# A change to a kernel

A Trainium2 kernel in Tile. Each change is traced through the code before it is run; then its result is given, and at the end why.

## The inputs

From the reference program:

~~~python
D_MODEL = 1024
BATCH = 1
SEQ = 256
DEPTH = 1
HEAD_DIM = 64
N_HEADS_MOBA = 8
N_HEADS_SB = 8
D_MOBA = N_HEADS_MOBA * HEAD_DIM
D_SB = N_HEADS_SB * HEAD_DIM
MOBA_BLOCK = 256
MOBA_TOP_K = 3
Q_CHUNK = 128
ROPE_THETA = 500000.0
ROPE_DIM = HEAD_DIM // 4
D_FF = 2816
FFN_RES = 0.5
EPS = 1e-6
D_IN = 3 * D_MOBA + 3 * D_SB + 2 * D_MODEL
NEG = -1e30
DEPTH_2 = 2
CHUNK = 64
N_MEM = 256
A_GROUPS = 4
A_GROUP_DIM = 128
A_WIDTH = A_GROUPS * A_GROUP_DIM
A_BLOCK = 128
FOX_HEADS = 8
FOX_HEAD_DIM = 64
FOX_WIDTH = FOX_HEADS * FOX_HEAD_DIM
Q_BLOCK = 128
POOL_WINDOWS = (2, 4, 8, 16)
POOL_GROUP_DIM = 128
POOL_WIDTH = len(POOL_WINDOWS) * POOL_GROUP_DIM
CONV_WIDTH = 512
CONV_K = 3
MIX_WIDTH = 1024
EVEN_IN = 2 * A_WIDTH + 3 * FOX_WIDTH + FOX_HEADS
ODD_IN = POOL_WIDTH + 3 * CONV_WIDTH
XA_HEADS = 4
XA_HEAD_DIM = 128
XA_WIDTH = XA_HEADS * XA_HEAD_DIM
D_FF_2 = -(-(8 * D_MODEL) // (3 * 256)) * 256
N_EVEN = (DEPTH_2 + 1) // 2
N_ODD = DEPTH_2 // 2
def setup_inputs(seed=0):
    out = dict(first_inputs(seed))
    for name, value in second_inputs(seed + 1).items():
        if name != "x":
            out[name + "_2"] = value
    return out
def setup_inputs(seed=0):
    import zlib
    import numpy as np
    out = dict(_drawn_inputs(seed))
    spreads = {}
    factors = {'b_gate': 8.0,
     'g_xa_2': 8.0,
     'g_mem_2': 5.558,
     'xa_gq_2': 8.0,
     'xa_gk_2': 8.0,
     'e_g_qn_2': 5.912,
     'e_g_kn_2': 5.207,
     'o_s_pool_2': 2.95}
    for name, (base, spread) in spreads.items():
        noise = np.random.default_rng([zlib.crc32(name.encode()), seed]).standard_normal(out[name].shape)
        drawn = base * np.exp(spread * noise) if base else spread * noise
        out[name] = __import__('jax').numpy.asarray(drawn.astype(out[name].dtype))
    for name, factor in factors.items():
        out[name] = (out[name] * factor).astype(out[name].dtype)
    return out
~~~

## The kernel

This version passes the check below. Parts that the changes do not touch are left out, as marked.

~~~python
import heapq
import math
from contextlib import ExitStack
import numpy as np
import concourse.bass as bass
import concourse.tile as tile
from concourse import mybir
from concourse._compat import with_exitstack
F32 = mybir.dt.float32
F32R = mybir.dt.float32r
I32 = mybir.dt.int32
AF = mybir.ActivationFunctionType
ALU = mybir.AluOpType
AX = mybir.AxisListType
NEG = -(2.0 ** 100)
EPS = 1e-6
NR, NH, NS, NX = 3, 5, 18, 6
OFF, NSPL, OFFM = 100, 4, 50
NWARM, D_HOLD = 16, 4500.0
P_SB, P_MO, P_FX = 5000.0, 5200.0, 2800.0
D_NORM, D_MEM, D_SB1, D_SB2, D_ROPE, D_SM1, D_SM2, D_FIN = 3400.0, 8000.0, 3600.0, 2200.0, 3500.0, 3200.0, 1600.0, 2000.0
D_GV, P_GV = 6500.0, 1500.0
D_CU1, D_N2, D_N1, D_V, D_FF, D_GM2, D_SC, D_GM, P_MEM = 2000.0, 4200.0, 3000.0, 1800.0, 3500.0, 4000.0, 1.0, 8000.0, 1000.0
D_KC, D_QC, D_AUG, D_U1, D_U2, D_CUM = 5000.0, 5500.0, 6000.0, 5000.0, 1400.0, 3000.0
SW = 528
VEC_ROWS = {}
# ... lines 27 to 31 left out
NVEC = _r
C_ID, C_MN, C_MT, C_GE, C_LE, C_ONE, C_FR, NCST = 0, 128, 384, 640, 768, 896, 1024, 1032
C_B0, C_B1, C_BX, NBAND = 0, 512, 1024, 1088
TRACE = None
CUR = ['']
def _constants():
    i = np.arange(128)
    c = np.zeros((128, NCST), np.float32)
    c[:, C_ID:C_ID + 128] = np.eye(128)
    for r in range(2):
        c[:, C_MN + r * 128:C_MN + (r + 1) * 128] = np.where(i[None, :] > i[:, None], NEG, 0.0)
        c[:, C_MT + r * 128:C_MT + (r + 1) * 128] = np.where(i[:, None] >= i[None, :], NEG, 0.0)
    c[:, C_GE:C_GE + 128] = i[:, None] >= i[None, :]
    c[:, C_LE:C_LE + 128] = i[:, None] <= i[None, :]
    c[:, C_ONE:C_ONE + 128] = 1.0
    c[:, C_FR:C_FR + 8] = (np.float32(500000.0) ** (-np.arange(8, dtype=np.float32) * np.float32(2.0) / np.float32(16)))[None]
    return c
def _bands():
    i = np.arange(128)
    c = np.zeros((128, NBAND), np.float32)
    s, t = i[:, None], i[None, :]
    for g, w in enumerate((2, 4, 8, 16)):
        inside = (s <= t) & (s > t - w)
        cnt = np.minimum(t + 1, w)
        c[:, C_B0 + g * 128:C_B0 + (g + 1) * 128] = inside / cnt - (s == t)
        c[:, C_B1 + g * 128:C_B1 + (g + 1) * 128] = inside / float(w) - (s == t)
        tt = np.arange(16)[None, :] + 128
        c[:, C_BX + g * 16:C_BX + (g + 1) * 16] = (s > tt - w) / float(w)
    return c
@with_exitstack
def tile_net(ctx: ExitStack, tc: tile.TileContext, I: dict, out: bass.AP):
    nc = tc.nc
    act, dve, pool, pe = nc.scalar, nc.vector, nc.gpsimd, nc.tensor
    cst = ctx.enter_context(tc.tile_pool(name="cst", bufs=1))
    wrp = ctx.enter_context(tc.tile_pool(name="wr", bufs=NR))
    whp = ctx.enter_context(tc.tile_pool(name="wh", bufs=NH))
    xp = ctx.enter_context(tc.tile_pool(name="xp", bufs=NX))
    slp = ctx.enter_context(tc.tile_pool(name="sl", bufs=NS))
    smp = ctx.enter_context(tc.tile_pool(name="sm", bufs=24))
    psb = ctx.enter_context(tc.tile_pool(name="psb", bufs=5, space=bass.MemoryType.PSUM))
    psz = ctx.enter_context(tc.tile_pool(name="psz", bufs=3, space=bass.MemoryType.PSUM))
    def S(name="s"):
        return slp.tile([128, SW], F32, tag="s", name=name)
    def SR(name="r"):
        t = slp.tile([128, SW], F32, tag="s", name=name)
        return t.bitcast(F32R)[:, 0:512].rearrange("p (a t) -> p a t", a=2)
    def X4(name="x4"):
        return xp.tile([128, 4, 2, 256], F32R, tag="x", name=name)
    def sm(name="m"):
        return smp.tile([128, 16], F32, tag="m", name=name)
    def PS(name="b"):
        return psb.tile([128, 512], F32, tag="b", name=name)
    def PZ(name="z"):
        return psz.tile([128, 512], F32, tag="z", name=name)
    clock, seq, events = [0.0], [0], []
    def at(delay, fn):
        seq[0] += 1
        heapq.heappush(events, (clock[0] + delay, seq[0], fn))
    def fire():
        due, _, fn = heapq.heappop(events)
        clock[0] = max(clock[0], due)
        fn()
    def poll():
        while events and events[0][0] <= clock[0]:
            fire()
    def co(gen, delay=0.0):
        tok = [False]
        def step():
            try:
                d = next(gen)
            except StopIteration:
                tok[0] = True
                return
            at(d, step)
        if delay:
            at(delay, step)
        else:
            step()
        return tok
    def need(*toks):
        for t in toks:
            while not t[0]:
                fire()
    def mm(o, l, r, start=True, stop=True):
        n = 1
        for d in r.shape[1:]:
            n *= d
        clock[0] += n / 2.4 * (1 if n >= 256 and r.dtype == F32R else 4)
        i = pe.matmul(o, l, r, start=start, stop=stop)
        if TRACE is not None:
            import sys as _s
            f = _s._getframe(1)
            TRACE[i.ins.name] = (f.f_code.co_name, f.f_lineno, CUR[0])
    def tbs(tb):
        return slice(tb * 128, tb * 128 + 128)
    ctx.enter_context(tc.manual_schedule(engines={mybir.EngineType.PE}))
    def XF(name="xf"):
        return xp.tile([128, 2048], F32, tag="x", name=name)
    plan = []
    def plan_cols(key, w, cols, kb=8):
        n = 2048 // kb
        for c in cols:
            plan.append((key, w[:, c * n:(c + 1) * n].rearrange("(k p) c -> p k c", p=128), kb))
    def plan_rows(key, w, order=None):
        for r in order or range(w.shape[0] // 256):
            plan.append((key, w[r * 256:(r + 1) * 256, :].rearrange("(k p) c -> p k c", p=128), 2))
    def plan_ffn(key, wg, wu, wd):
        for p in range(11):
            plan_cols(key + "g", wg, [p])
            plan_cols(key + "u", wu, [p])
        plan_rows(key + "d", wd)
    EORDER = [2, 3, 0, 1]
# ... lines 144 to 154 left out
    for l in range(2):
        if l == 0:
# ... lines 157 to 162 left out
            plan_rows("ewout", I["e_w_out_2"][0], EORDER)
        else:
            w = I["o_w_in_2"][0]
            plan_cols("zc", w, [0, 1])
# ... lines 167 to 175 left out
        plan_ffn(f"s{l}", I["w_gate_2"][l], I["w_up_2"][l], I["w_down_2"][l])
    st = {"load": 0, "split": 0, "get": 0, "done": 0}
    raw, split = {}, {}
    def load_next():
        i = st["load"]
        if i >= len(plan):
            return
        st["load"] += 1
        key, ap, kb = plan[i]
        t = wrp.tile([128, 2048], F32, tag="w", name=f"w_{key}{i}")
        d = t.rearrange("p (k c) -> p k c", k=kb)
        if i:
            nc.sync.dma_start(d, ap)
        else:
            nc.sync.dma_start(d[:, 0:4, :], ap[:, 0:4, :])
            nc.sync.dma_start(x[1], xin[1])
            nc.sync.dma_start(d[:, 4:8, :], ap[:, 4:8, :])
        raw[i] = t
    def split_next():
        i = st["split"]
        if i >= len(plan):
            return
        st["split"] += 1
        key, ap, kb = plan[i]
        t = raw.pop(i)
        hl = whp.tile([128, 2, 2048], F32R, tag="h", name=f"h_{key}{i}")
# ... lines 202 to 204 left out
        for c in range(NSPL):
            s = slice(c * (2048 // NSPL), (c + 1) * (2048 // NSPL))
            act.activation(hi[:, s], t[:, s], AF.Copy)
            dve.tensor_sub(lo[:, s], t[:, s], hi[:, s].bitcast(F32))
        tc.cur_priority = p0
        split[i] = (hi.rearrange("p (k c) -> p k c", k=kb), lo.rearrange("p (k c) -> p k c", k=kb))
    def get(key):
        i = st["get"]
        assert plan[i][0] == key, (plan[i][0], key)
        while st["split"] <= i:
            fire()
        st["get"] += 1
        CUR[0] = f"{key}{i}"
        return split.pop(i)
    def done(n=1):
        for _ in range(n):
            st["done"] += 1
            while st["split"] < min(st["done"] + NH, st["load"]):
                split_next()
                load_next()
    def mm_ws(o, W, jj, aT, m=128):
        hi, lo = W
        nk = hi.shape[1]
        cs = slice(jj * m, jj * m + m)
        for k in range(nk):
            xh, xl = aT(k)[:, 0, :], aT(k)[:, 1, :]
            mm(o, hi[:, k, cs], xh, k == 0, False)
            mm(o, hi[:, k, cs], xl, False, False)
            mm(o, lo[:, k, cs], xh, False, k == nk - 1)
            poll()
    def mm_nat(o, W, aT, tb):
        hi, lo = W
        nk = hi.shape[1]
        for k in range(nk):
            xh, xl = aT(k)[:, 0, tbs(tb)], aT(k)[:, 1, tbs(tb)]
            mm(o, xh, hi[:, k, :], k == 0, False)
            mm(o, xh, lo[:, k, :], False, False)
            mm(o, xl, hi[:, k, :], False, k == nk - 1)
            poll()
    def mm_rows(acc, W, kk, a, tb, n, first, last):
        hi, lo = W
        ah, al = a[:, 0, tbs(tb)], a[:, 1, tbs(tb)]
        ns = slice(n * 512, (n + 1) * 512)
        mm(acc, ah, hi[:, kk, ns], first, False)
        mm(acc, ah, lo[:, kk, ns], False, False)
        mm(acc, al, hi[:, kk, ns], False, last)
        poll()
    def nat_skew(key, aT, toks):
        W = [get(key), get(key)]
        bk = [PS("pn"), PS("pn")]
        for tb in range(2):
            need(toks[tb])
            for i in range(2):
                mm_nat(bk[tb][:, i * 256:(i + 1) * 256], W[i], aT, tb)
            if tb == 1:
                done(2)
            yield bk[tb]
    def nat_piece(key, aT):
        W = get(key)
        bk = PS("pn")
        for tb in range(2):
            mm_nat(bk[:, tb * 256:(tb + 1) * 256], W, aT, tb)
        done()
        return bk
    def ws_piece(key, aT):
        W = get(key)
        bk = PS("pw")
        for jj in range(2):
            mm_ws(bk[:, jj * 256:jj * 256 + 256], W, jj, aT)
        done()
        return bk
    def tail(W, aT, accs, started, coef, post, atoks=None):
        n = len(W)
        toks = []
        order = [(h, i) for i in range(n) for h in range(2)] if atoks else [(h, i) for h in range(2) for i in range(n)]
        for tb in range(2):
            for h, i in order:
                if atoks:
                    need(atoks[tb][i])
                for kk in range(2):
                    mm_rows(accs[tb][h], W[i], kk, aT(2 * i + kk), tb, h, not started and i == 0 and kk == 0,
                            i == n - 1 and kk == 1)
                if i == n - 1:
                    s = slice(h * 512, (h + 1) * 512)
                    with tc.high_priority():
                        if coef == 1.0:
                            dve.tensor_add(x[tb][:, s], accs[tb][h], x[tb][:, s])
                        else:
                            dve.scalar_tensor_tensor(x[tb][:, s], accs[tb][h], coef, x[tb][:, s], ALU.mult, ALU.add)
            toks.append(co(post(tb)))
        nxt["tok"] = toks
        if "stt" in nxt:
            a, b = nxt["sqr"], nxt["stt"]
            def held():
                with tc.issue_after(a.ins), tc.issue_after(b.ins):
                    done(n)
            at(D_HOLD, held)
        else:
            done(n)
    def out_proj(key, n, aT, post, atoks=None, mid=()):
        accs = [[PS("acc"), PS("acc")] for _ in range(2)]
        W = [get(key), get(key)]
        if n == 4:
            for tb in range(2):
                for i in range(2):
                    for kk in range(2):
                        for h in range(2):
                            mm_rows(accs[tb][h], W[i], kk, aT(2 * i + kk), tb, h, i == 0 and kk == 0, False)
                    if tb == 1:
                        done()
            need(*mid)
            W = [get(key), get(key)]
            tail(W, lambda k: aT(4 + k), accs, True, 1.0, post)
        else:
            tail(W, aT, accs, False, 1.0, post, atoks)
    x = [cst.tile([128, 1024], F32, name=f"x{tb}") for tb in range(2)]
    xin = I["x"].rearrange("o (b p) d -> (o b) p d", p=128)
    act.preload_act_table_set("silu_and_others")
    ck = cst.tile([128, NCST], F32, name="ck")
    for i in range(2):
        nc.sync.dma_start(x[0][:, i * 512:(i + 1) * 512], xin[0][:, i * 512:(i + 1) * 512])
    nc.sync.dma_start(ck[:, 0:128], I["cst"][:, 0:128])
    def bcast(dst, src, n):
        nc.sync.dma_start(dst, src.rearrange("(o n) -> o n", o=1).broadcast_to([128, n]))
    def gains(src):
        g = [S("g")[:, 0:512], S("g")[:, 0:512]]
        for i in range(2):
            bcast(g[i], src[i * 512:(i + 1) * 512], 512)
        return g
    g1 = gains(I["ffn1_norm"][0])
    for _ in range(NR):
        load_next()
    vec = cst.tile([128, NVEC], F32, name="vec")
    pos_i = cst.tile([128, 2], I32, name="pos_i")
    def late_loads():
        nc.sync.dma_start(ck[:, 128:NCST], I["cst"][:, 128:NCST])
        nc.sync.dma_start(vec, I["vec"])
        nc.gpsimd.dma_start(pos_i, I["positions"].rearrange("o (b p) -> (o p) b", p=128))
    ident = ck[:, C_ID:C_ID + 128]
    cr = cst.tile([128, 640], F32R, name="cr")
    mhalf = cst.tile([128, 16], F32, name="mhalf")
    dve.memset(mhalf, -0.5)
    def col(name, i=0):
        r, c = VEC_ROWS[name]
        return vec[:, r + i:r + i + 1]
    def transposes(t, srcs, rows=128):
        clock[0] += 107.0 * len(srcs)
        for i, a in enumerate(srcs):
            pe.transpose(t[0:rows, i * 128:(i + 1) * 128], a, ident)
    def row_rstd(halves, junk):
        ss, v, r = sm("ss"), sm("v"), sm("rs")
        for i in range(2):
            nxt["sqr"] = act.activation(junk[i], halves[i], AF.Square, accum_out=ss[:, i:i + 1])
        dve.tensor_scalar(v[:, 0:1], ss[:, 0:1], 1.0 / 1024, EPS, ALU.mult, ALU.add)
        dve.scalar_tensor_tensor(v[:, 1:2], ss[:, 1:2], 1.0 / 1024, v[:, 0:1], ALU.mult, ALU.add)
        pool.tensor_tensor(r[:, 0:1], v[:, 1:2], mhalf[:, 0:1], ALU.pow)
        return r[:, 0:1]
    warm = cst.tile([128, 128], F32, name="warm")
    dve.memset(warm, 0.0)
    wps = PZ("warm")
    for _ in range(NWARM):
        pe.matmul(wps[:, 0:128], warm, warm, start=True, stop=True)
    def halves_of(t):
        return [t[:, 0:512], t[:, 512:1024]]
    def split_to(hi, lo, src, scale=None):
        if scale is None:
            act.activation(hi, src, AF.Copy)
            dve.tensor_sub(lo, src, hi.bitcast(F32))
        else:
            act.activation(hi, src, AF.Copy, scale=scale)
            dve.scalar_tensor_tensor(lo, src, scale, hi.bitcast(F32), ALU.mult, ALU.subtract)
    def blocks(t, a=4):
        return t.rearrange("p (k t) -> p k t", k=a)
    def norm_T(src, g, dst, tb, r=None, lat=None):
        xs = [S("xs")[:, 0:512], S("xs")[:, 0:512]]
        with tc.high_priority():
            if r is None:
                r = row_rstd(src, xs)
            for i in range(2):
                nxt["stt"] = dve.scalar_tensor_tensor(xs[i], src[i], r, g[i], ALU.mult, ALU.mult)
        yield lat or D_NORM
        for i in range(2):
            with tc.high_priority():
                t = PZ("t")
                transposes(t, [xs[i][:, tbs(k)] for k in range(4)])
                split_to(dst[i][:, :, 0, tbs(tb)], dst[i][:, :, 1, tbs(tb)], blocks(t))
            yield 100
    def kview(tiles):
        return lambda k: tiles[k // 4][:, k % 4]
    nxt = {}
    def norm_post(src):
        g = gains(src)
        def post(tb):
            if tb == 0:
                nxt["xT"] = [X4("xT"), X4("xT")]
            return norm_T(halves_of(x[tb]), g, nxt["xT"], tb)
        return post
    def ffn(key, coef, mk_post):
        aT = kview(nxt["xT"])
        hx = [X4("hT"), X4("hT")]
        hs = {}
        def hT(j):
            return hx[j // 4][:, j % 4] if j < 8 else hs[j]
        W = [get(key + "g"), get(key + "u")]
        toks, ftok = nxt["tok"], []
        def first(bk, tb):
            a = S("a")
            act.activation(a[:, 0:256], bk[:, 0:256], AF.Silu)
            dve.tensor_tensor(a[:, 256:512], a[:, 0:256], bk[:, 256:512], ALU.mult)
            yield D_FF
            t = PZ("t")
            transposes(t, [a[:, 256:384], a[:, 384:512]])
            split_to(hx[0][:, 0:2, 0, tbs(tb)], hx[0][:, 0:2, 1, tbs(tb)], blocks(t[:, 0:256], 2))
        bks = [PS("gu"), PS("gu")]
        for a, tb in ((0, 0), (0, 1), (1, 0), (1, 1)) if key == "f1" else ((0, 0), (1, 0), (0, 1), (1, 1)):
            need(toks[tb])
            mm_nat(bks[tb][:, a * 256:(a + 1) * 256], W[a], aT, tb)
            if a == 1:
                ftok.append(co(first(bks[tb], tb)))
        done(2)
        for p in range(1, 11):
            W = [get(key + "g"), get(key + "u")]
            for jj in range(2):
                j = 2 * p + jj
                bk = PS("gu")
                for i in range(2):
                    mm_ws(bk[:, i * 256:(i + 1) * 256], W[i], jj, aT)
                a = S("a")
                act.activation(a[:, 0:256], bk[:, 0:256], AF.Silu)
                dve.tensor_tensor(a[:, 256:512], a[:, 0:256], bk[:, 256:512], ALU.mult)
                if j >= 8:
                    hs[j] = SR("hT")
                split_to(hT(j)[:, 0, :], hT(j)[:, 1, :], a[:, 256:512])
            done(2)
        need(*ftok)
        acc = [[PS("acc"), PS("acc")] for _ in range(2)]
        for p in range(8):
            W = get(key + "d")
            for kk in range(2):
                for tb in range(2):
                    for n in range(2):
                        mm_rows(acc[tb][n], W, kk, hT(2 * p + kk), tb, n, p == 0 and kk == 0, False)
            done()
            if p == 4:
                post = mk_post()
        W = [get(key + "d") for _ in range(3)]
        tail(W, lambda k: hT(16 + k), acc, True, coef, post)
    nxt["xT"] = [X4("xT"), X4("xT")]
    nxt["tok"] = [co(norm_T(halves_of(x[0]), g1, nxt["xT"], 0, None, 1.0))]
    h0 = nxt["sqr"], nxt["stt"]
    nxt["tok"].append(co(norm_T(halves_of(x[1]), g1, nxt["xT"], 1, None, D_N1)))
    with tc.issue_after(h0[0].ins), tc.issue_after(h0[1].ins):
        split_next()
    load_next()
    with tc.issue_after(nxt["sqr"].ins), tc.issue_after(nxt["stt"].ins):
        split_next()
    load_next()
    for _ in range(NH - 2):
        split_next()
        load_next()
    at(10000.0, late_loads)
    ffn("f1", 0.5, lambda: norm_post(I["mix_norm"][0]))
    dve.tensor_copy(cr, ck[:, 0:640])
    identR, mnR, mtR = cr[:, 0:128], cr[:, C_MN:C_MN + 256], cr[:, C_MT:C_MT + 256]
    cc = cst.tile([128, 2, 4, 16], F32, name="cc")
    sn = cst.tile([128, 2, 4, 16], F32, name="sn")
    hb = cst.tile([128, 16], F32, name="hb")
    def tables():
        pf = sm("pf")
        dve.tensor_copy(pf[:, 0:2], pos_i)
        c1 = 6.28125
        rest = 2 * math.pi - c1
        c2 = float((np.array([rest], np.float32).view(np.uint32) & np.uint32(0xFFFFF000)).view(np.float32)[0])
        c3 = float(np.float32(rest - c2))
        pi_f = float(np.nextafter(np.float32(math.pi), np.float32(0)))
        for tb in range(2):
            an, kf, r, s2 = sm("an")[:, 0:8], sm("kf")[:, 0:8], sm("r")[:, 0:8], sm("s2")
            dve.tensor_scalar(an, ck[:, C_FR:C_FR + 8], pf[:, tb:tb + 1], None, ALU.mult)
            dve.tensor_scalar(kf, an, 1.0 / (2 * math.pi), None, ALU.mult)
            dve.tensor_scalar(kf, kf, 12582912.0, None, ALU.add)
            dve.tensor_scalar(kf, kf, -12582912.0, None, ALU.add)
            dve.scalar_tensor_tensor(r, kf, -c1, an, ALU.mult, ALU.add)
            dve.scalar_tensor_tensor(r, kf, -c2, r, ALU.mult, ALU.add)
            dve.scalar_tensor_tensor(r, kf, -c3, r, ALU.mult, ALU.add)
            dve.tensor_scalar(r, r, pi_f, -pi_f, ALU.min, ALU.max)
            act.activation(s2[:, 0:8], r, AF.Sin, scale=0.5)
            act.activation(s2[:, 8:16], r, AF.Sin)
            dve.tensor_tensor(s2[:, 0:8], s2[:, 0:8], s2[:, 0:8], ALU.mult)
            for h in range(4):
                for o in (0, 8):
                    dve.tensor_scalar(cc[:, tb, h, o:o + 8], s2[:, 0:8], -2.0, 1.0, ALU.mult, ALU.add)
                    dve.tensor_scalar(sn[:, tb, h, o:o + 8], s2[:, 8:16], 1.0 if o else -1.0, None, ALU.mult)
        r0 = VEC_ROWS["b_gate"][0]
        dve.tensor_scalar(hb, vec[:, r0:r0 + 16], 0.5, None, ALU.mult)
    tables()
    aT = kview(nxt["xT"])
    def to_yT(src, yT, tb):
        t = PZ("t")
        transposes(t, [src[:, tbs(k)] for k in range(4)])
        split_to(yT[:, :, 0, tbs(tb)], yT[:, :, 1, tbs(tb)], blocks(t))
    def after(toks, gen):
        while not all(t[0] for t in toks):
            yield 300.0
        yield from gen
    def pair(t, pr):
        return t[pr // 2][:, (pr % 2) * 256:(pr % 2) * 256 + 256]
    vb = [S("vb"), S("vb")]
    for tb, bk in enumerate(nat_skew("sbv", aT, nxt["tok"])):
        act.activation(vb[tb][:, 0:512], bk, AF.Copy)
    qb, kb_ = [S("qb"), S("qb")], [S("kb"), S("kb")]
    for dst, sc in ((qb, 0.125), (kb_, 1.0)):
        for p in range(2):
            bk = ws_piece("sbqk", aT)
            last = act.activation(dst[p][:, 0:512], bk, AF.Copy, scale=sc)
    def sb_head(h, ob):
        pr, r = h // 2, (h % 2) * 64
        q, k = pair(qb, pr)[r:r + 64], pair(kb_, pr)[r:r + 64]
        z = PZ("z")
        mm(z[:, 0:256], identR, mtR, True, False)
        mm(z[:, 0:128], k[:, 0:128], q[:, 0:128], False, False)
        mm(z[:, 128:256], k[:, 128:256], q[:, 128:256], False, True)
        mm(z[:, 256:384], k[:, 0:128], q[:, 128:256])
        zs, a = S("zs")[:, 0:384], S("a")[:, 0:384]
        act.activation(a, z[:, 0:384], AF.Abs)
        dve.tensor_copy(zs, z[:, 0:384])
        act.activation(a, a, AF.Exp, scale=-1.0)
        act.activation(a, a, AF.Ln, bias=1.0)
        dve.scalar_tensor_tensor(a, zs, 0.0, a, ALU.max, ALU.add)
        yield D_SB1
        c = PZ("c")
        ge, one = ck[:, C_GE:C_GE + 128], ck[:, C_ONE:C_ONE + 128]
        mm(c[:, 0:256], ge, a[:, 0:256])
        mm(c[:, 256:384], ge, a[:, 256:384], True, False)
        mm(c[:, 256:384], one, a[:, 128:256], False, True)
        dve.tensor_sub(zs, zs, c[:, 0:384])
        act.activation(zs, zs, AF.Exp)
        yield D_SB2
        hs = slice(h * 64, h * 64 + 64)
        mm(ob[0][:, hs], zs[:, 0:128], vb[0][:, hs])
        mm(ob[1][:, hs], zs[:, 256:384], vb[0][:, hs], True, False)
        mm(ob[1][:, hs], zs[:, 128:256], vb[1][:, hs], False, True)
    ybT = X4("ybT")
    def sb_finish(ob):
        ys = [S("yn")[:, 0:512] for _ in range(2)]
        for tb in range(2):
            act.activation(ys[tb], ob[tb], AF.Copy)
        yield 1500.0
        for tb in range(2):
            to_yT(ys[tb], ybT, tb)
    with tc.issue_after(last.ins):
        act.preload_act_table_set("natural_log_exp_and_others")
    ob = [PS("ob"), PS("ob")]
    sbt = [co(sb_head(h, ob), 1200.0 + P_SB * h) for h in range(8)]
    sbt.append(co(after(list(sbt), sb_finish(ob))))
    def rope_T(bk, dst):
        qr = S("qr")[:, 0:512]
        act.activation(qr, bk, AF.Copy)
        b3, q3 = bk.rearrange("p (h d) -> p h d", d=64), qr.rearrange("p (h d) -> p h d", d=64)
        t1 = S("rt")
        ta = t1[:, 0:128].rearrange("p (h d) -> p h d", d=16)
        tb_ = t1[:, 128:256].rearrange("p (h d) -> p h d", d=16)
        c_, s_ = cc.rearrange("p b h d -> p (b h) d"), sn.rearrange("p b h d -> p (b h) d")
        dve.tensor_tensor(ta, b3[:, :, 0:16], c_, ALU.mult)
        dve.tensor_tensor(tb_[:, :, 0:8], b3[:, :, 8:16], s_[:, :, 0:8], ALU.mult)
        dve.tensor_tensor(tb_[:, :, 8:16], b3[:, :, 0:8], s_[:, :, 8:16], ALU.mult)
        dve.tensor_add(q3[:, :, 0:16], ta, tb_)
        yield D_ROPE
        t = PZ("t")
        transposes(t, [qr[:, tb * 256 + pr * 128:tb * 256 + pr * 128 + 128] for pr in range(2) for tb in range(2)])
        act.activation(dst[:, 0:512], t, AF.Copy)
    qa, ka = [S("qa"), S("qa")], [S("ka"), S("ka")]
    rtok = []
    for dst in (qa, ka):
        for p in range(2):
            rtok.append(co(rope_T(nat_piece("moba", aT), dst[p])))
    va = [S("va")[:, 0:512].rearrange("p (b c) -> p b c", b=2) for _ in range(2)]
    for p in range(2):
        act.activation(va[p].rearrange("p b c -> p (b c)"), nat_piece("moba", aT), AF.Copy)
    def softmax_head(h, q, k, v, scale, sums, ob):
        z = PZ("z")
        mm(z[:, 0:256], identR, mnR, True, False)
        mm(z[:, 0:128], q[:, 0:128], k[:, 0:128], False, False)
        mm(z[:, 128:256], q[:, 128:256], k[:, 128:256], False, True)
        mm(z[:, 256:384], q[:, 128:256], k[:, 0:128])
        m = sm("mx")
# ... lines 590 to 600 left out
        pt = S("pt")
        act.activation(pt[:, 0:384], t[:, 0:384], AF.Copy)
        yield D_SM2
        hs = slice(h * 64, h * 64 + 64)
        mm(ob[0][:, hs], pt[:, 0:128], v(h, 0))
        mm(ob[1][:, hs], pt[:, 256:384], v(h, 0), True, False)
        mm(ob[1][:, hs], pt[:, 128:256], v(h, 1), False, True)
    def softmax_finish(sums, yT, ob):
        rc = sm("rc")
        dve.reciprocal(rc, sums)
        ys = [S("yn")[:, 0:512] for _ in range(2)]
        for tb in range(2):
            dve.tensor_tensor(ys[tb].rearrange("p (h d) -> p h d", d=64),
                              ob[tb].rearrange("p (h d) -> p h d", d=64),
                              rc[:, tb * 8:tb * 8 + 8].rearrange("p (h o) -> p h o", o=1).to_broadcast([128, 8, 64]),
                              ALU.mult)
        yield D_FIN
        for tb in range(2):
            to_yT(ys[tb], yT, tb)
    yaT = X4("yaT")
    sums = sm("sums")
    ob = [PS("ob"), PS("ob")]
    def moba(h):
        r = (h % 2) * 64
        return softmax_head(h, pair(qa, h // 2)[r:r + 64], pair(ka, h // 2)[r:r + 64],
                            lambda h, tb: va[h // 4][:, tb, (h % 4) * 64:(h % 4) * 64 + 64], 0.125, sums, ob)
    need(*sbt[:8])
    need(*rtok)
    mt = [co(moba(h), 1.0 + P_MO * h) for h in range(8)]
    mt.append(co(after(list(mt), softmax_finish(sums, yaT, ob))))
    gx = [XF("gt"), XF("gt")]
    gt = [gx[p // 4][:, (p % 4) * 512:(p % 4) * 512 + 512] for p in range(8)]
# ... lines 633 to 640 left out
    for c in range(2):
        W = [get("bra"), get("brb")]
        for jj in range(4):
            j = c * 4 + jj
            bk = PS("br")
            mm_ws(bk[:, 0:256], W[0], jj, lambda k: yaT[:, k])
            mm_ws(bk[:, 256:512], W[1], jj, lambda k: ybT[:, k])
            a = S("ma")
            o = (j % 2) * 256
            dve.scalar_tensor_tensor(a[:, 0:256], gt[j // 2][:, o:o + 256], 1.0, bk[:, 0:256], ALU.add, ALU.mult)
            dve.scalar_tensor_tensor(a[:, 256:512], gt[4 + j // 2][:, o:o + 256], 1.0, bk[:, 256:512], ALU.add, ALU.mult)
            dve.tensor_add(a[:, 0:256], a[:, 0:256], a[:, 256:512])
            split_to(mT[c][:, jj, 0, :], mT[c][:, jj, 1, :], a[:, 0:256], 0.5)
        done(2)
    out_proj("wout", 4, kview(mT), norm_post(I["ffn2_norm"][0]))
    def mk_post_first():
        fg = gains(I["final_norm"])
        gm = gains(I["g_mix_2"][0])
        def post(tb):
# ... lines 660 to 665 left out
            with tc.high_priority():
# ... lines 667 to 674 left out
                dve.scalar_tensor_tensor(v[:, 1:2], ss[:, 3:4], 1.0 / 1024, v[:, 4:5], ALU.mult, ALU.add)
                pool.tensor_tensor(r[:, 0:2], v[:, 0:2], mhalf[:, 0:2], ALU.pow)
            gen = norm_T(xg, gm, nxt["xT"], tb, r[:, 1:2], D_N2)
            yield next(gen)
# ... lines 679 to 684 left out
    def mem_T(l):
# ... lines 686 to 688 left out
        for mb in range(2):
            ms = [S("ms")[:, 0:512], S("ms")[:, 0:512]]
            for i in range(2):
                nc.sync.dma_start(ms[i], mr[mb][:, i * 512:(i + 1) * 512])
            msl.append(ms)
        def scale(mb):
            p0 = tc.cur_priority
            tc.cur_priority = p0 + OFFM
            j = S("j")[:, 0:512]
            r = row_rstd(msl[mb], [j, j])
            for i in range(2):
                dve.scalar_tensor_tensor(msl[mb][i], msl[mb][i], r, g[i], ALU.mult, ALU.mult)
            tc.cur_priority = p0
        def turn(mb, dst):
            for i in range(2):
                t = PZ("t")
                transposes(t, [msl[mb][i][:, tbs(k)] for k in range(4)])
                split_to(dst[i][:, :, 0, tbs(mb)], dst[i][:, :, 1, tbs(mb)], blocks(t))
                yield P_MEM
        def go():
            dst = [X4("mT"), X4("mT")]
            nxt["mtok"] = [co(turn(mb, dst), 1.0 + 2 * P_MEM * mb) for mb in range(2)]
            nxt["mT"] = kview(dst)
        return scale, go
    def head_norm(src, dst, nh, hd):
        sq = S("sq")[:, 0:512]
        nxt["sq"] = act.activation(sq, src, AF.Square)
        ss, v, r = sm("ss")[:, 0:nh], sm("v")[:, 0:nh], sm("rs")[:, 0:nh]
        dve.reduce_sum(ss, sq.rearrange("p (h d) -> p h d", d=hd), axis=AX.X)
        dve.tensor_scalar(v, ss, 1.0 / hd, EPS, ALU.mult, ALU.add)
        pool.tensor_tensor(r, v, mhalf[:, 0:nh], ALU.pow)
        dve.tensor_tensor(dst, src.rearrange("p (h d) -> p h d", d=hd),
                          r.rearrange("p (h o) -> p h o", o=1).to_broadcast([128, nh, hd]), ALU.mult)
    def xattn(l, mk_post):
# ... lines 723 to 728 left out
        def k_chain(p, bk):
            n = S("xn")[:, 0:512]
            head_norm(bk, n.rearrange("p (h d) -> p h d", d=128), 4, 128)
            yield D_KC
            t = PZ("t")
            transposes(t, [n[:, (mb * 2 + i) * 128:(mb * 2 + i + 1) * 128] for i in range(2) for mb in range(2)])
            act.activation(kT[p][:, 0:512], t, AF.Copy, scale=gk)
            yield 900.0
        def q_chain(tb, bk):
            n = S("xn")[:, 0:512]
            head_norm(bk, n.rearrange("p (h d) -> p h d", d=128), 4, 128)
            yield D_QC
            t = PZ("t")
            transposes(t, [n[:, tbs(k)] for k in range(4)])
            for i in range(2):
                d3 = blocks(qT[i][:, 0:512], 2)[:, :, tbs(tb)]
                act.activation(d3, blocks(t[:, i * 256:(i + 1) * 256], 2), AF.Copy, scale=gq)
            yield 1000.0
# ... lines 747 to 750 left out
        for tb, bk in enumerate(nat_skew("xq", aT, xtok)):
# ... lines 752 to 797 left out
    def even():
# ... lines 799 to 803 left out
        wfl = wfs[:, 64:128].rearrange("p (k c) -> p k c", c=8)
        split_to(wfh, wfl, wf)
        bsb = S("bsb")[:, 0:512]
        bcast(bsb, I["e_b_s_2"][0].rearrange("g t -> (g t)"), 512)
        ws = S("ws")[:, 0:512].rearrange("p (g t) -> p g t", g=4)
        nc.sync.dma_start(ws, I["wsT"].rearrange("g s t -> s g t"))
        bf = sm("bf")
        for tb in range(2):
# ... lines 812 to 817 left out
        for tb, bk in enumerate(nat_skew("fv", aT, nxt["tok"])):
            last = act.activation(fv[tb][:, 0:512], bk, AF.Copy)
        with tc.issue_after(last.ins):
            act.preload_act_table_set("natural_log_exp_and_others")
# ... lines 822 to 824 left out
        def cums():
            fs = S("fs")[0:8, 0:256]
            act.activation(fs, fb[0:8, 0:256], AF.Copy)
            yield D_CU1
            t = PZ("t")
# ... lines 830 to 838 left out
            cb = PZ("cb")
            le, one = ck[:, C_LE:C_LE + 128], ck[:, C_ONE:C_ONE + 128]
            mm(cb[:, 0:8], le, lf[:, 0:8])
            mm(cb[:, 8:16], le, lf[:, 8:16], True, False)
            mm(cb[:, 8:16], one, lf[:, 0:8], False, True)
            act.activation(cs, cb[:, 0:16], AF.Copy)
        ctok = co(cums())
        qk = [XF("fqT"), XF("fkT")]
        qT, kT = [[t[:, i * 512:(i + 1) * 512] for i in range(4)] for t in qk]
        def aug(p, bk, isq, g, dst):
# ... lines 849 to 853 left out
            if isq:
                pool.memset(a[:, :, 64:65], 1.0)
                dve.tensor_copy(a4[:, :, :, 65], c4)
            else:
                dve.tensor_scalar(a4[:, :, :, 64], c4, -1.0, None, ALU.mult)
                pool.memset(a[:, :, 65:66], 1.0)
            yield D_AUG
            for hh in range(2):
# ... lines 862 to 864 left out
                if hh == 0:
                    act.activation(d, t[0:66, :], AF.Copy, scale=g[0:66])
                else:
                    dve.tensor_scalar(d, t[0:66, :], g[0:66], None, ALU.mult)
                yield 900.0
        atok = []
        for key, isq, g, dst in (("fq", True, gq[:, 0:1], qT), ("fk", False, gk, kT)):
            for p in range(2):
                atok.append(co(aug(p, nat_piece(key, aT), isq, g, dst)))
        sums = sm("sums")
        ybT, yaT = X4("ybT"), X4("yaT")
        ob = [PS("ob"), PS("ob")]
        def fox(h):
            return softmax_head(h, qT[h // 2][0:66, (h % 2) * 256:(h % 2) * 256 + 256],
                                kT[h // 2][0:66, (h % 2) * 256:(h % 2) * 256 + 256],
                                lambda h, tb: fv[tb][:, h * 64:h * 64 + 64], 1.0, sums, ob)
        turn = [0]
        def head(h):
            while not (atok[h // 4][0] and atok[2 + h // 4][0] and turn[0] == h):
                yield 200.0
            def nxt_turn():
                turn[0] = h + 1
            at(P_FX, nxt_turn)
            yield from fox(h)
        pool.memset(ws[64:128, :, 0:64], 0.0)
        scale_mem, go_mem = mem_T(0)
        ft = [co(head(h), 1.0 + h) for h in range(8)]
        ft.append(co(after(list(ft), softmax_finish(sums, ybT, ob))))
        gv, ut = [S("gv")[:, 0:512] for _ in range(2)], [S("ut")[:, 0:512] for _ in range(2)]
        for p in range(2):
            act.activation(gv[p], nat_piece("gv", aT), AF.Copy)
            at(D_SC, lambda p=p: scale_mem(p))
        for p in range(2):
            act.activation(ut[p], ws_piece("gu", aT), AF.Copy)
        need(*ft[:8])
        with tc.issue_after(nxt["exp"].ins):
            for t in gv + ut:
                act.activation(t, t, AF.Gelu_apprx_tanh)
        def gmlp(p):
# ... lines 904 to 911 left out
            for i in range(2):
                g = p * 2 + i
                s = slice(i * 256, i * 256 + 256)
                dve.scalar_tensor_tensor(blocks(t[:, s], 2), blocks(b[:, s], 2), col("e_g_v_2", g),
                                         bsb[:, tbs(g)].rearrange("p (o t) -> p o t", o=1).to_broadcast([128, 2, 128]),
                                         ALU.mult, ALU.add)
            dve.tensor_tensor(t, t, ut[p], ALU.mult)
            split_to(yaT[:, 2 * p:2 * p + 2, 0, :], yaT[:, 2 * p:2 * p + 2, 1, :], blocks(t, 2))
            yield 2500.0
        gtok = [co(gmlp(p)) for p in range(2)]
        need(*ft)
        at(D_GM, go_mem)
        y = kview([ybT, yaT])
        post = norm_post(I["g_xa_2"][0])
        out_proj("ewout", 4, y, post, None, gtok)
    def odd():
        aT = kview(nxt["xT"])
        wp = S("wp")[:, 0:512].rearrange("p (g d) -> p g d", g=4)
        nc.sync.dma_start(wp, I["o_w_pool_2"][0].rearrange("g c d -> c g d"))
        bd = [S("bd")[:, 0:512], S("bd")[:, 0:512], S("bd")[:, 0:64]]
        for t, o, n in zip(bd, (C_B0, C_B1, C_BX), (512, 512, 64)):
            nc.sync.dma_start(t, I["bands"][:, o:o + n])
        zc = [S("zc")[:, 0:512] for _ in range(2)]
        for tb, bk in enumerate(nat_skew("zc", aT, nxt["tok"])):
            act.activation(zc[tb], bk, AF.Copy)
        ycT, ydT = X4("ycT"), X4("ydT")
        def pools(gp):
            yield 1500.0 + 2500.0 * gp
            b = PZ("pl")
            for i in range(2):
# ... lines 942 to 944 left out
                mm(b[:, o:o + 128], zc[0][:, tbs(g)], b0)
                mm(b[:, o + 128:o + 144], zc[1][:, tbs(g)], b1[:, 0:16], True, False)
                mm(b[:, o + 128:o + 144], zc[0][:, tbs(g)], bx, False, True)
                mm(b[:, o + 144:o + 256], zc[1][:, tbs(g)], b1[:, 16:128])
            pt = S("plT")[:, 0:512]
            act.activation(pt, b, AF.Copy)
            yield 1500.0
            b2 = PZ("pl2")
            for i in range(2):
                mm(b2[:, i * 256:i * 256 + 256], wp[:, gp * 2 + i, :], pt[:, i * 256:i * 256 + 256])
            for i in range(2):
                g = gp * 2 + i
                split_to(ycT[:, g, 0, :], ycT[:, g, 1, :], b2[:, i * 256:i * 256 + 256], col("o_s_pool_2", g))
        ptok = [co(pools(gp)) for gp in range(2)]
        hd = [S("hd")[:, 0:512] for _ in range(2)]
        for p in range(2):
            act.activation(hd[p], ws_piece("hd", aT), AF.Copy)
        xg = [S("xg").rearrange("p (a t) -> p a t", a=2) for _ in range(2)]
        cv = [S("cv")[:, 0:512] for _ in range(2)]
        for p in range(2):
            pool.memset(xg[p][:, :, 0:2], 0.0)
            b = ws_piece("gc", aT)
            dve.tensor_tensor(xg[p][:, :, 2:258], blocks(b, 2), blocks(hd[p], 2), ALU.mult)
            for jj in range(2):
                j = 2 * p + jj
                c = cv[p][:, jj * 256:jj * 256 + 256]
                dve.tensor_scalar(c, xg[p][:, jj, 0:256], col("o_conv_w_2", j), None, ALU.mult)
                dve.scalar_tensor_tensor(c, xg[p][:, jj, 1:257], col("o_conv_w_2", 4 + j), c, ALU.mult, ALU.add)
                dve.scalar_tensor_tensor(c, xg[p][:, jj, 2:258], col("o_conv_w_2", 8 + j), c, ALU.mult, ALU.add)
        scale_mem, go_mem = mem_T(1)
        for mb in range(2):
            scale_mem(mb)
        for p in range(2):
            W = get("gb")
            for jj in range(2):
                b = PS("pg")
                mm_ws(b[:, 0:256], W, jj, aT)
                t = S("yd")[:, 0:256]
                dve.tensor_tensor(t, b[:, 0:256], cv[p][:, jj * 256:jj * 256 + 256], ALU.mult)
                split_to(ydT[:, 2 * p + jj, 0, :], ydT[:, 2 * p + jj, 1, :], t)
            done()
        need(*ptok)
        at(D_GM2, go_mem)
        out_proj("owout", 4, kview([ycT, ydT]), norm_post(I["g_xa_2"][1]))
    def last_post(tb):
        nc.sync.dma_start(out.rearrange("o (b p) d -> (o b) p d", p=128)[tb], x[tb])
        yield 1.0
    even()
    xattn(0, lambda: norm_post(I["g_ffn_2"][0]))
    ffn("s0", 1.0, lambda: norm_post(I["g_mix_2"][1]))
    odd()
    xattn(1, lambda: norm_post(I["g_ffn_2"][1]))
    ffn("s1", 1.0, lambda: last_post)
    assert st["get"] == len(plan)
_DIRECT = ["x", "positions", "ffn1_norm", "mix_norm", "ffn2_norm", "g_mix_2", "g_xa_2", "g_mem_2", "g_ffn_2", "ffn1_w_gate", "ffn1_w_up", "ffn1_w_down", "w_in", "w_branch_moba", "w_branch_sb", "w_out",
           "ffn2_w_gate", "ffn2_w_up", "ffn2_w_down", "final_norm", "mem_2", "xa_wq_2", "xa_wkv_2", "xa_wo_2",
           "w_gate_2", "w_up_2", "w_down_2", "e_w_in_2", "e_b_f_2", "e_b_s_2", "e_w_out_2", "o_w_in_2",
           "o_w_pool_2", "o_w_out_2"]
def _arrays(inputs):
    a = {n: np.ascontiguousarray(inputs[n]) for n in _DIRECT}
    rows = []
    for n, (r, c) in VEC_ROWS.items():
        v = np.asarray(inputs[n]).reshape(-1)
        if n in ("e_g_qn_2", "e_g_kn_2"):
            v = np.concatenate([v, np.ones(64, np.float32)])
        rows.append(v.reshape(c, 128))
    a["vec"] = np.ascontiguousarray(np.concatenate(rows).T)
    a["wsT"] = np.ascontiguousarray(np.asarray(inputs["e_w_s_2"])[0].transpose(0, 2, 1))
    a["cst"] = _constants()
    a["bands"] = _bands()
    return a
def kernel(**inputs):
    import concourse.bacc as bacc
    from concourse.bass_utils import run_bass_kernel_spmd
    nc = bacc.Bacc("TRN2", target_bir_lowering=False, num_devices=1)
    arrays = {f"in_{n}_dram": a for n, a in _arrays(inputs).items()}
    I = {n[3:-5]: nc.dram_tensor(n, a.shape, mybir.dt.from_np(a.dtype), kind="ExternalInput").ap()
         for n, a in arrays.items()}
    out = nc.dram_tensor("out_0_dram", (1, 256, 1024), F32, kind="ExternalOutput").ap()
    with tile.TileContext(nc) as tc:
        tile_net(tc, I, out)
    r = run_bass_kernel_spmd(nc, [arrays], core_ids=[0])
    return r.results[0]["out_0_dram"]
~~~

## The check

Each version is built for the chip and then run in the instruction-level simulator with its race detector on. The run must end, and the outputs must be finite and agree with the reference within bounds. A version can fail by a data race, a semaphore race, a deadlock, NaN or inf, wrong values, a read of memory that it has not written, or a refusal by the build. The simulator fills memory that was never written with NaN and refuses most reads of bytes that still belong to an earlier tile. Tile gives a tile its slot at its first write; tiles of one tag take their slots in the order in which the code first writes them, while other ready work may be reordered; a deadlock over slots is found when the kernel is built.

## Change 1, to the kernel above

~~~diff
--- before.py
+++ after.py
@@ -275,6 +275,7 @@
         return bk
     def tail(W, aT, accs, started, coef, post, atoks=None):
         n = len(W)
+        o = out.rearrange("o (b p) d -> (o b) p d", p=128) if st["get"] == len(plan) else None
         toks = []
         order = [(h, i) for i in range(n) for h in range(2)] if atoks else [(h, i) for h in range(2) for i in range(n)]
         for tb in range(2):
@@ -284,7 +285,13 @@
                 for kk in range(2):
                     mm_rows(accs[tb][h], W[i], kk, aT(2 * i + kk), tb, h, not started and i == 0 and kk == 0,
                             i == n - 1 and kk == 1)
-                if i == n - 1:
+                if i == n - 1 and o is not None:
+                    m = 2 if tb and h else 1
+                    for c in range(m):
+                        s = slice(h * 512 + c * (512 // m), h * 512 + (c + 1) * (512 // m))
+                        dve.tensor_add(x[tb][:, s], accs[tb][h][:, s.start - h * 512:s.stop - h * 512], x[tb][:, s])
+                        (nc.scalar if c else nc.sync).dma_start(o[tb][:, s], x[tb][:, s])
+                elif i == n - 1:
                     s = slice(h * 512, (h + 1) * 512)
                     with tc.high_priority():
                         if coef == 1.0:
@@ -341,7 +348,7 @@
         nc.sync.dma_start(vec, I["vec"])
         nc.gpsimd.dma_start(pos_i, I["positions"].rearrange("o (b p) -> (o p) b", p=128))
     ident = ck[:, C_ID:C_ID + 128]
-    cr = cst.tile([128, 640], F32R, name="cr")
+    cr = cst.tile([128, C_FR], F32R, name="cr")
     mhalf = cst.tile([128, 16], F32, name="mhalf")
     dve.memset(mhalf, -0.5)
     def col(name, i=0):
@@ -464,7 +471,8 @@
         load_next()
     at(10000.0, late_loads)
     ffn("f1", 0.5, lambda: norm_post(I["mix_norm"][0]))
-    dve.tensor_copy(cr, ck[:, 0:640])
+    dve.tensor_copy(cr, ck[:, 0:C_FR])
+    geR, oneR = cr[:, C_GE:C_GE + 128], cr[:, C_ONE:C_ONE + 128]
     identR, mnR, mtR = cr[:, 0:128], cr[:, C_MN:C_MN + 256], cr[:, C_MT:C_MT + 256]
     cc = cst.tile([128, 2, 4, 16], F32, name="cc")
     sn = cst.tile([128, 2, 4, 16], F32, name="sn")
@@ -520,37 +528,38 @@
         pr, r = h // 2, (h % 2) * 64
         q, k = pair(qb, pr)[r:r + 64], pair(kb_, pr)[r:r + 64]
         z = PZ("z")
-        mm(z[:, 0:256], identR, mtR, True, False)
+        mm(z[:, 0:512].rearrange("p (a t) -> p a t", t=256)[:, :, 0:128], identR, blocks(mtR, 2), True, False)
         mm(z[:, 0:128], k[:, 0:128], q[:, 0:128], False, False)
-        mm(z[:, 128:256], k[:, 128:256], q[:, 128:256], False, True)
-        mm(z[:, 256:384], k[:, 0:128], q[:, 128:256])
+        mm(z[:, 256:384], k[:, 128:256], q[:, 128:256], False, True)
+        mm(z[:, 128:256], k[:, 0:128], q[:, 128:256])
         zs, a = S("zs")[:, 0:384], S("a")[:, 0:384]
+        ah, al = S("ah").bitcast(F32R)[:, 0:512], S("al").bitcast(F32R)[:, 0:512]
+        for t in (ah, al):
+            pool.memset(t[:, 384:512].bitcast(F32), 0.0)
         act.activation(a, z[:, 0:384], AF.Abs)
         dve.tensor_copy(zs, z[:, 0:384])
         act.activation(a, a, AF.Exp, scale=-1.0)
         act.activation(a, a, AF.Ln, bias=1.0)
         dve.scalar_tensor_tensor(a, zs, 0.0, a, ALU.max, ALU.add)
+        split_to(ah[:, 0:384], al[:, 0:384], a)
         yield D_SB1
         c = PZ("c")
-        ge, one = ck[:, C_GE:C_GE + 128], ck[:, C_ONE:C_ONE + 128]
-        mm(c[:, 0:256], ge, a[:, 0:256])
-        mm(c[:, 256:384], ge, a[:, 256:384], True, False)
-        mm(c[:, 256:384], one, a[:, 128:256], False, True)
+        mm(c[:, 0:384], geR, ah[:, 0:384], True, False)
+        mm(c[:, 0:384], geR, al[:, 0:384], False, False)
+        mm(c[:, 128:384], oneR, ah[:, 256:512], False, False)
+        mm(c[:, 128:384], oneR, al[:, 256:512], False, True)
         dve.tensor_sub(zs, zs, c[:, 0:384])
         act.activation(zs, zs, AF.Exp)
         yield D_SB2
         hs = slice(h * 64, h * 64 + 64)
-        mm(ob[0][:, hs], zs[:, 0:128], vb[0][:, hs])
-        mm(ob[1][:, hs], zs[:, 256:384], vb[0][:, hs], True, False)
-        mm(ob[1][:, hs], zs[:, 128:256], vb[1][:, hs], False, True)
+        o = pair(ob, pr)[r:r + 64]
+        mm(o, vb[0][:, hs], zs[:, 0:256], True, False)
+        mm(o[:, 128:256], vb[1][:, hs], zs[:, 256:384], False, True)
     ybT = X4("ybT")
     def sb_finish(ob):
-        ys = [S("yn")[:, 0:512] for _ in range(2)]
-        for tb in range(2):
-            act.activation(ys[tb], ob[tb], AF.Copy)
-        yield 1500.0
-        for tb in range(2):
-            to_yT(ys[tb], ybT, tb)
+        for i in range(2):
+            split_to(ybT[:, 2 * i:2 * i + 2, 0, :], ybT[:, 2 * i:2 * i + 2, 1, :], blocks(ob[i], 2))
+        yield 1.0
     with tc.issue_after(last.ins):
         act.preload_act_table_set("natural_log_exp_and_others")
     ob = [PS("ob"), PS("ob")]
@@ -987,7 +996,6 @@
         at(D_GM2, go_mem)
         out_proj("owout", 4, kview([ycT, ydT]), norm_post(I["g_xa_2"][1]))
     def last_post(tb):
-        nc.sync.dma_start(out.rearrange("o (b p) d -> (o b) p d", p=128)[tb], x[tb])
         yield 1.0
     even()
     xattn(0, lambda: norm_post(I["g_ffn_2"][0]))
~~~

### Trace

1. The hunks, in diff order.
- `tail`: new name `o`; on the last tail it adds four or five pieces into `x[tb]` and starts the output DMAs from sync, plus one from scalar.
- `cr`: pool `cst`, from [128, 640] to [128, C_FR] = [128, 1024], F32R.
- The copy into `cr` widens; `geR` and `oneR` are new views of it.
- `sb_head`: z columns are permuted, tag "s" gains `ah` and `al`, GpSimd memsets are added, the c matmuls become F32R, and the output is now transposed into `ob`.
- `sb_finish`: no "yn" tiles and no transposes; it splits straight from PSUM into `ybT`.
- `last_post`: its DMA is removed.

2. Does `o` switch on only for the final tail? `ffn` takes `W = [get(key + "d") for _ in range(3)]` before calling `tail`, and the closing assert is `st["get"] == len(plan)`. Only s1's three last gets reach `len(plan)`, so earlier tails keep `o = None`. There coef is 1.0, so `tensor_add` is the right operation.
- Trips: (tb 0, h 0) gives columns 0:512; (0, 1) gives 512:1024; (1, 0) gives 0:512; (1, 1) has m = 2, giving 512:768 and 768:1024.
- The accumulator slice for the last is 256:512, which matches. The DRAM pieces are disjoint and cover all 2 × 1024 columns.
- Each DMA reads the slice that the preceding add wrote, and Tile orders that read after that write. This closes, and the removed DMA in `last_post` is fully replaced.

3. Who writes `cr[:, 640:1024]` before `geR` and `oneR` are read? `dve.tensor_copy(cr, ck[:, 0:C_FR])` reads `ck`, whose columns 128:NCST come from `late_loads`, scheduled at clock 10000 inside the first FFN. C_GE is 640 and C_ONE is 896, so the views end at 1024. The values are 0 and 1. The contents close.

4. Does the larger `cr` fit? It adds 384 × 4 = 1536 bytes per partition. The pools are printed, so the sum can be formed.
- `wr`: 3 × 2048 × 4 = 24576.
- `wh`: 5 × (2 × 2048 × 4) = 5 × 16384 = 81920.
- `xp`: 6 × 8192 = 49152.
- `sl`: 18 × 528 × 4 = 18 × 2112 = 38016.
- `sm`: 24 × 64 = 1536.
- These five make 195200.

5. The `cst` pool, one buffer per tile.
- `x0`, `x1`: 8192. `ck`: 1032 × 4 = 4128. `cr` after the change: 4096.
- `warm`: 512. `cc`: 2 × 4 × 16 × 4 = 512. `sn`: 512.
- `mhalf`: 64. `hb`: 64. `pos_i`: 8.
- These make 18088, without `vec`, whose NVEC is set in omitted lines.
- The total without `vec` is 195200 + 18088 = 213288 bytes.

6. What is the limit? The Trainium skill's SBUF page gives 224 KiB active and 16 KiB reserved for DMA descriptors, about 208 KiB usable, which is 212992 bytes. 213288 exceeds that by 296 bytes before `vec` and any padding. `vec` holds at least b_gate's 16 columns and the convolution's 12, so more than 100 further bytes.
Does the same sum admit the passing version? There it is 213288 − 1536 = 211752, leaving 1240 bytes for `vec` and padding. That is consistent: the old kernel fits narrowly, the new one does not. All these pools are entered on `ctx` and stay open through `tile_net`, so none shares space with another. Omitted lines can only add tiles. The skill's figure carries an "about", so a small margin of doubt remains.

7. `sb_head`, first matmuls. The 3-D output names columns 0:128 and 256:384 of one bank, with `blocks(mtR, 2)` as moving operand, [128, 2, 128], N = 256. Key 0 × query 0 adds onto 0:128, and key 1 × query 1 onto 256:384. Then `z[:, 128:256]` uses `first_mm`. It clears the bank's written-bits, but both other groups have already finished and the data stays. This closes.

8. The suffix sums. `c[:, 0:384]` gets ge times `ah`, then `al`. Then `oneR` times `ah[:, 256:512]` lands on `c[:, 128:384]`: columns 128:256 (key 0, query 1) receive the sum over key block 1, as the old `one` matmul gave, and 256:384 receive the memset zeros. The first matmul set the bits on 0:384, so all later ones add. `split_to` writes `ah`, `al` 0:384 and the memset writes 384:512, so no byte is unwritten. The memset writes through an F32 view of what a F32R matmul reads; the Trainium skill does not say whether the build objects to that. GpSimd writes SBUF only, which is legal.

9. The transposed output. `pair(ob, pr)[r:r+64]` is 64 partitions from 0 or 64 and 256 columns. `vb[0][:, hs]` is [128, 64], so M = 64, matching. Keys 0 go with `zs[:, 0:256]` (both query halves), and keys 1 add to `o[:, 128:256]`, query half 1.
Could another head clear bits between the two matmuls? They are issued with no yield between them. Later heads in the bank use other quadrants or other columns, and `first_mm` clears bits only. This closes.

10. `sb_finish`: `blocks(ob[i], 2)` is [128, 2, 256], matching `ybT[:, 2 * i:2 * i + 2, 0, :]`. Channel h·64 + d sits at block h // 2, partition (h % 2)·64 + d, the layout the old transposes gave. All eight heads precede it through `after`.

11. Slots of tag "s": counting the yields alone, two heads overlap for about 800 ns of the emission clock (5800 against 5000 spacing). If two heads, three of qa/ka and a rope chain are live together, the count is 8 head tiles, 6 of vb/qb/kb, 3 of qa/ka and 2 rope temporaries, 19 against 18. The rope temporary `rt` is freed by VectorE alone, and `a` is freed after its split, so the extra request can be met without later PE work. No cycle is seen.

12. Weighing: arithmetic, layout and ordering close. The certain-looking fault is step 6: the enlarged `cr` takes SBUF past 212992 bytes, met at allocation, before anything runs. A possible second objection is the F32 memset feeding F32R, also a build matter. The forecast is a refusal by the build for lack of SBUF space.

Verdict before the run: the build refuses it (chance of passing: 17 in 100).

### Result

The version was refused by the build.

~~~text
ValueError: Not enough space for pool "sm" with 1.5 kb per partition, max_allocated=0 in MemoryType.SB. There was 0.84375 kb per partition left
  Pool allocated at kernel.py:70
  line 1033, in kernel: tile_net(tc, I, out)
~~~

## Trying a fix

Trace step 6 found it. Line 1033 calls `tile_net`; pool "sm" wants 1.5 kb, its 24 tiles of 64 bytes, and 0.84375 kb is left, so 672 bytes are missing. The 1536 bytes added to `cr` cause that. Dropping its unused C_LE columns and taking `warm` from tag "s" returns 512 bytes each.

~~~diff
--- before.py
+++ after.py
@@ -349,5 +349,5 @@
         nc.gpsimd.dma_start(pos_i, I["positions"].rearrange("o (b p) -> (o p) b", p=128))
     ident = ck[:, C_ID:C_ID + 128]
-    cr = cst.tile([128, C_FR], F32R, name="cr")
+    cr = cst.tile([128, C_ONE], F32R, name="cr")
     mhalf = cst.tile([128, 16], F32, name="mhalf")
     dve.memset(mhalf, -0.5)
@@ -367,5 +367,5 @@
         pool.tensor_tensor(r[:, 0:1], v[:, 1:2], mhalf[:, 0:1], ALU.pow)
         return r[:, 0:1]
-    warm = cst.tile([128, 128], F32, name="warm")
+    warm = S("warm")[:, 0:128]
     dve.memset(warm, 0.0)
     wps = PZ("warm")
@@ -472,6 +472,7 @@
     at(10000.0, late_loads)
     ffn("f1", 0.5, lambda: norm_post(I["mix_norm"][0]))
-    dve.tensor_copy(cr, ck[:, 0:C_FR])
-    geR, oneR = cr[:, C_GE:C_GE + 128], cr[:, C_ONE:C_ONE + 128]
+    dve.tensor_copy(cr[:, 0:C_LE], ck[:, 0:C_LE])
+    dve.tensor_copy(cr[:, C_LE:C_ONE], ck[:, C_ONE:C_FR])
+    geR, oneR = cr[:, C_GE:C_GE + 128], cr[:, C_LE:C_ONE]
     identR, mnR, mtR = cr[:, 0:128], cr[:, C_MN:C_MN + 256], cr[:, C_MT:C_MT + 256]
     cc = cst.tile([128, 2, 4, 16], F32, name="cc")
~~~

The patch frees 1024 bytes against 672 missing, leaving 352 after "sm". `oneR` now reads columns 768:896, filled from C_ONE. `warm` takes one of 18 slots beside four norm tiles and two gains, and its last readers are the first PE instructions. The main risks are hidden ones: the F32 memsets that feed F32R matmuls, and the extra "s" tiles `ah` and `al`. Passing is somewhat more likely than not. Chance of passing: 66 in 100.

The patched version passed the check.

The run confirms that every pool now fits and that the memsets and added "s" tiles pass; it was not run on a chip. The patch cures the fault for the check. It gives up one "s" slot during the warm-up matmuls and splits one copy in two. Either saving alone returns 512 bytes, fewer than the 672 missing, so both are needed. The two equal 128-column halves of each mask in `cr` are another place to save, untried.

## Why change 1 failed

The deciding rule is that all SBUF pools open at once must fit together in one partition's usable bytes; it is the build's, and the skill's about 208 KiB agrees with it. The build names the pool that no longer finds room, while the growth is in `cst`. Before the change the narrower `cr` left 864 bytes over once "sm" was placed, and that margin protected these lines.

On a chip. The build refuses this version, so no program exists and nothing reaches a chip.

The trace in hindsight. The forecast was right, and by the right cause: steps 4 to 6 decided it.

Step 6's 296 bytes before `vec` recounts correctly against the skill's approximate limit. The size of `vec` rested on left-out lines, and the result settles the doubt over the margin. Step 11 left the "s" slots partly to argument; the patched version has the same head code, so no slot deadlock arises there. The F32 memset of bytes that an F32R matmul reads, doubted in steps 8 and 12, also stands in the patched version and is accepted by the check.

To carry over. When a change enlarges the largest tile of a tag, or adds a tag or a buffer, in any SBUF pool of a kernel whose SBUF is nearly full, add up all pools open at once in bytes per partition, each tag's largest tile times its buffers, against about 208 KiB. The refusal may name another pool.
